# A change to a kernel

A Trainium2 kernel in raw Bass. Each change is traced through the code before it is run; then its result is given, and at the end why.

## The inputs

From the reference program:

~~~python
D_MODEL = 1024
BATCH = 1
SEQ = 512
DEPTH = 1
N_META = 16
BLOCK = 128
LEAD = BLOCK
FOX_HD = 64
FOX_HEADS = D_MODEL // FOX_HD
FOX_W = FOX_HEADS * FOX_HD
RET_HEADS = 4
RET_DK = D_MODEL // (2 * RET_HEADS)
RET_DV = 2 * RET_DK
RET_QK = RET_HEADS * RET_DK
RET_V = RET_HEADS * RET_DV
D_FF = ((8 * D_MODEL // 3 + 127) // 128) * 128
IN_SIZES = (FOX_W, FOX_W, FOX_W, FOX_HEADS, RET_QK, RET_QK, RET_V, RET_V, D_MODEL, D_MODEL)
N_IN = sum(IN_SIZES)
IN_SPLITS = [int(s) for s in np.cumsum(IN_SIZES)[:-1]]
EPS = 1e-6
GN_EPS = 1e-5
ROPE_BASE = 10000.0
FORGET_BIAS_INIT = 3.0
NEG = -1e30
_first_inputs = first_inputs
_narrow_inputs = first_inputs
CHUNK = 64
EPS_2 = 1e-5
N_BRANCH = 2
GMLP_BLOCK = 128
GMLP_WIDTH = 1024
GMLP_GROUPS = 8
GMLP_GDIM = GMLP_WIDTH // GMLP_GROUPS
SSM_INNER = 2 * D_MODEL
SSM_HEAD_DIM = 64
SSM_HEADS = SSM_INNER // SSM_HEAD_DIM
SSM_GROUPS = 4
SSM_HPG = SSM_HEADS // SSM_GROUPS
SSM_STATE = 128
SSM_CONV = 4
SSM_CHUNK = CHUNK
def setup_inputs(seed=0):
    out = dict(first_inputs(seed))
    for name, value in second_inputs(seed + 1).items():
        if name != "x":
            out[name + "_2"] = value
    for name, value in third_inputs(seed + 2).items():
        if name != "x":
            out[name + "_3"] = value
    return out
def setup_inputs(seed=0):
    import zlib
    import numpy as np
    out = dict(_drawn_inputs(seed))
    spreads = {}
    factors = {}
    for name, (base, spread) in spreads.items():
        noise = np.random.default_rng([zlib.crc32(name.encode()), seed]).standard_normal(out[name].shape)
        drawn = base * np.exp(spread * noise) if base else spread * noise
        out[name] = jnp.asarray(drawn.astype(out[name].dtype))
    for name, factor in factors.items():
        out[name] = (out[name] * factor).astype(out[name].dtype)
    return out
~~~

## The kernel

This version passes the check below. Parts that the changes do not touch are left out, as marked.

~~~python
from contextlib import ExitStack
import numpy as np
import concourse.bass as bass
from concourse import mybir
F32 = mybir.dt.float32
ALU = mybir.AluOpType
ACT = mybir.ActivationFunctionType
AX = mybir.AxisListType
P = 128
T = 512
META = 16
TM = T + META
HALF = TM // 2
NT = T // P
D = 1024
# ... lines 16 to 29 left out
def cols(buf, start, width, rows=P, row0=0):
# ... lines 31 to 55 left out
    def wait(self, n=None):
        self.eng.wait_ge(*self.sem(self.n if n is None else n))
class Product:
    def __init__(self, stream, weights, kt, slots, columns, width, ksplit=1, depth=None):
        self.stream, self.kt, self.slots, self.columns, self.width, self.ksplit = stream, kt, slots, columns, width, ksplit
# ... lines 61 to 63 left out
        self.first = stream.slots_planned
# ... lines 65 to 82 left out
        for c0, width, column in self.columns(k // self.ksplit):
# ... lines 84 to 104 left out
        self.at = 0
# ... lines 106 to 114 left out
class Kernel:
    def __init__(self, nc, ctx):
# ... lines 117 to 120 left out
        self.ps = ctx.enter_context(nc.psum_tensor("psum", [P, 8 * T], F32))
        self.ident, self.ones, self.head_ones, self.causal = (self.sb(ctx, name, P) for name in ("identity", "ones", "head_ones", "causal_mask"))
# ... lines 123 to 127 left out
        self.x_landed = [self.sems.take(16) for _ in range(KD)]
        self.gain_landed, self.tables_landed, self.constants = self.sems.take(16), self.sems.take(16 * 4), self.sems.take(1)
    def bank(self, b, width=T, rows=P, at=0):
        return self.ps[0:rows, b * T + at:b * T + at + width]
    def wide(self, b, width, rows=P):
        return self.bank(b, rows=rows) if width == T else self.ps[0:rows, b * T:(b + 2) * T].rearrange("p (h n) -> p h n", n=T)[:, :, 0:HALF]
    def sb(self, ctx, name, width, rows=P):
# ... lines 135 to 137 left out
class TileNorm:
    def __init__(self, K, X, U, gain, eps, made, width=T, bank=6):
        self.K, self.X, self.U, self.gain, self.eps, self.made, self.width, self.first_bank = K, X, U, gain, eps, made, width, bank
# ... lines 141 to 147 left out
        self.scaled = take(KD)
# ... lines 149 to 164 left out
    def tile_act(self, act, c):
        act.wait_ge(*self.made(c + 1))
        act.activation(self.u(c), self.x(c), ACT.Copy, scale=self.gain(c)).then_inc(self.unscaled.h, 1)
# ... lines 168 to 187 left out
        K, own = self.K, self.K.own_act.of(act)
        r = self.r() if self.width == T else split(self.r())
        act.wait_ge(*self.summed(1))
        own(act.activation(r, K.wide(self.first_bank, self.width), ACT.Ln, scale=1.0 / D, bias=K.eps[self.eps][:, :]))
        own.wait()
        act.activation(r, r, ACT.Exp, scale=-0.5).then_inc(self.rooted.h, 1)
class ScaledNorm(TileNorm):
# ... lines 195 to 198 left out
        self.squared, self.added, self.summed, self.rooted, self.scaled = take(KD), take(KD - 3), take(1), take(1), take(KD)
    def prime_act(self, act):
        act.activation(self.K.primed[:, :], self.K.ones[:, 0:1], ACT.Ln)
    def tile_act(self, act, c):
# ... lines 203 to 206 left out
        act.activation(self.u(c), self.x(c), ACT.Copy, scale=self.gain(c)).then_inc(self.unscaled.h, 1)
# ... lines 208 to 221 left out
    def scale_tiles_dve(self, dve, r, done):
        for c in range(KD):
            dve.wait_ge(*(self.passed(c + 1) if c < KD - 1 else done))
            dve.tensor_tensor(self.u(c), self.u(c), r, ALU.mult).then_inc(self.scaled.h, 1)
    def prepare_dve(self, dve):
        pass
class DoubleNorm(ScaledNorm):
# ... lines 229 to 236 left out
        self.squared, self.added, self.summed, self.rooted, self.scaled = take(KD), take(KD - 3), take(2), take(3), take(KD)
        self.weighed, self.gained = take(1), take(1)
# ... lines 239 to 243 left out
        K = self.K
        gains = K.column["final_norm_w_2"], K.column["norm1_g_3"]
        dve.tensor_tensor(K.gains[:, :], *(K.vectors[:, at:at + KD] for at in gains), ALU.mult).then_inc(self.gained.h, 1)
    def tile_act(self, act, c):
# ... lines 248 to 254 left out
        act.activation(self.u(c), self.x(c), ACT.Copy, scale=self.K.gains[:, c:c + 1]).then_inc(self.unscaled.h, 1)
# ... lines 256 to 274 left out
    def root_act(self, act):
        K, own, r, second = self.K, self.K.own_act.of(act), self.first_r, self.second_r
        act.wait_ge(*self.summed(1))
        own(act.activation(r, K.bank(6), ACT.Ln, scale=1.0 / D, bias=K.eps[self.eps][:, :]))
# ... lines 279 to 282 left out
        act.wait_ge(*self.weighed(1))
        own(act.activation(second, second, ACT.Ln, scale=1.0 / D, bias=K.eps[self.second_eps][:, :]))
        own.wait()
        act.activation(second, second, ACT.Exp, scale=-0.5).then_inc(self.rooted.h, 1)
    def scale_dve(self, dve, done):
        K, own, first, second = self.K, self.K.own_dve.of(dve), self.first_r, self.second_r
        dve.wait_ge(*self.rooted(1))
        dve.wait_ge(*self.summed(2))
        dve.tensor_tensor(second, second, K.bank(7), ALU.mult).then_inc(self.weighed.h, 1)
# ... lines 292 to 298 left out
class FeedForward:
    BANK = {1: 6, 2: 0, 6: 1, 3: 2, 4: 3, 5: 4, 7: 5}
    UP_ORDER, DOWN_ORDER = (1, 2, 3, 6, 5, 7, 4), (1, 2, 6, 5, 7, 3, 4)
    def __init__(self, K, X, U, up, down, norm, width=T, conv=None, out=None):
        self.K, self.X, self.U, self.up, self.down, self.norm, self.width, self.conv, self.out = K, X, U, up, down, norm, width, conv, out
# ... lines 304 to 308 left out
        self.one, self.three, self.five, self.copied = (take(self.jobs) for _ in range(4))
# ... lines 310 to 316 left out
    def work(self, at, width=None):
        return self.K.work[:, at:at + (self.H if width is None else width)]
    def hidden(self, a, part=None):
        at = a * self.width
# ... lines 321 to 332 left out
        at = self.BANK[m] * T
# ... lines 334 to 340 left out
        K = self.K
# ... lines 342 to 358 left out
        K, own = self.K, self.K.own_pool.of(pool)
        n, pairs = self.weights_of(plan, k)
        at = plan.slot_of(k) * SLOT
# ... lines 362 to 374 left out
        own = self.K.own_pool.of(pool)
# ... lines 376 to 398 left out
        K, norm, up = self.K, self.norm, self.up
# ... lines 400 to 417 left out
        K, up = self.K, plan is self.up
        n, pairs = self.weights_of(plan, k)
        first, last_part = k % plan.ksplit == 0, k % plan.ksplit == plan.ksplit - 1
# ... lines 421 to 441 left out
    def bank_free_pe(self, pe, j, m):
# ... lines 443 to 446 left out
        elif m == 1:
            pe.wait_ge(*self.copied(j))
# ... lines 449 to 454 left out
    def up_right(self, pe, g, m, p):
# ... lines 456 to 460 left out
        if g == 1:
            if m < 3:
                pe.wait_ge(*self.norm.scaled(2 * p + kt + 1))
# ... lines 464 to 472 left out
        kt, half = {1: (0, 0), 2: (1, 0), 3: (1, 1), 7: (0, 1)}[m]
# ... lines 474 to 502 left out
    def copy_act(self, act, j):
# ... lines 504 to 506 left out
        act.activation(self.m1(), self.banks(1, 1), ACT.Copy).then_inc(self.copied.h, 1)
# ... lines 508 to 537 left out
    def first_dve(self, dve):
        K, norm = self.K, self.norm
        dve.wait_ge(*norm.rooted(1))
        for c in range(KD):
            dve.wait_ge(*(self.passed(c + 1) if c < KD - 1 else self.up.done(0)))
            dve.tensor_tensor(norm.u(c), norm.u(c), norm.r(), ALU.mult).then_inc(norm.scaled.h, 1)
# ... lines 544 to 552 left out
        dve.wait_ge(*norm.scaled(KD))
# ... lines 554 to 561 left out
    def three_dve(self, dve, j, at):
        dve.wait_ge(*self.copied(j + 1))
# ... lines 564 to 567 left out
        own = self.K.own_dve.of(dve)
# ... lines 569 to 583 left out
        K, own = self.K, self.K.own_dve.of(dve)
# ... lines 585 to 592 left out
        before = [own(dve.tensor_scalar(acc[ct], raw[ct], weight[ct][0], vector(K, name_b)(channel[ct]), ALU.mult, ALU.add))
                  for ct in range(2)]
# ... lines 595 to 609 left out
        own, at, up = self.K.own_dve.of(dve), 2 * c * TM, self.up.groups
# ... lines 611 to 627 left out
        self.buf, self.width, self.top = buf, width, 0
    def put(self, width):
        at = self.top
        self.top += width
        assert self.top <= self.width, (self.top, self.width)
        return at
    def __call__(self, at, width, rows=slice(0, P)):
        return self.buf[rows, at:at + width]
    def blocks(self, at, count, stride, width, rows=slice(0, P)):
# ... lines 637 to 640 left out
    def two(self, first, second, count, stride, width, rows=slice(0, P)):
        return self.strided(first, (stride, count), (second - first, 2), (1, width), rows=rows)
def by(ap, n):
    return ap.rearrange("p (x n) -> p x n", n=n)
def same(ap, count):
    return ap.unsqueeze(1).to_broadcast([ap.shape[0], count, ap.shape[1]])
def spread(ap, width):
    return ap.unsqueeze(len(ap.shape)).to_broadcast(list(ap.shape) + [width])
def half(h):
    return slice(64 * h, 64 * h + 64)
FOX_HEADS = 16
FOX_PAIRS = FOX_HEADS // 2
# ... lines 653 to 656 left out
PAIR_UNITS = 2 * NT
# ... lines 658 to 661 left out
class FirstMixer:
    def __init__(self, K, d, tables, X, U, plans, scratch, norm):
        self.K, self.d, self.tables, self.X, self.U, self.plans, self.scratch, self.norm = K, d, tables, X, U, plans, scratch, norm
# ... lines 665 to 668 left out
    def places(self):
        A = self.A = Arena(self.K.work, WORK)
        self.q, self.k = A.put(KD * T), A.put(KD * TM)
        self.v, self.rv, self.rvm = A.put(NT * D), A.put(NT * D), A.put(D)
        self.rq, self.rk = A.put(RET_HEADS * T), A.put(RET_HEADS * TM)
        self.ga = A.put(KD * T)
# ... lines 675 to 681 stand in the diff
        self.meta_min, self.total = A.put(2 * PAIR_UNITS), A.put(2 * PAIR_UNITS)
        self.ngain, self.eps, self.b = A.put(1), A.put(1), A.put(1)
        self.stats, self.mv, self.rstd = A.put(6 * NT), A.put(2 * NT), A.put(NT)
        self.zeta = A.put(3 * RET_HEADS)
        self.um = self.ga
        self.sq, self.rr = self.ga + D, self.ga + D + 2 * TM
        self.fz, self.fm, self.fa, self.one, self.cmask = (self.rv + i * TM for i in range(5))
        self.decay, self.xi = self.vm, self.vm + T
        self.kz, self.qx, self.st = self.L, self.L + T, self.L + 2 * T
        self.R, self.yn = self.pt, self.ncb
        self.kzm = self.vbd
        self.g, self.gb = self.v, self.k
        self.hot, self.line, self.bucket = self.L, self.pt, self.ncb
    def take_signals(self):
        K = self.K
        self.s = {name: K.sems.take(n) for name, n in dict(
            line_loaded=32, line_cleared=1, line_scaled=1, line_made=2, line_copied=2, line_stored=16,
# ... lines 699 to 707 stand in the diff
    def early_sync(self, sp):
        A, S, tb = self.A, self.s, self.tables
        for k in range(3):
# ... lines 711 to 717 stand in the diff
        self.K.stream.run(sp, self.plans["fox_f"], ahead=False)
        self.plans["fox_q"].send(sp, 3)
        sp.wait_ge(*S["line_cleared"](1))
        sp.dma_start(A(self.bucket, NSA_HEADS, slice(0, BUCKETS)), self.d["rel_bias_3"]).then_inc(S["line_loaded"].h, 16)
        sp.dma_start(A(self.hot, 2 * T, slice(0, BUCKETS + 1)), tb["bucket_onehot"]).then_inc(S["line_loaded"].h, 16)
# ... lines 723 to 725 left out
        line = A(self.line, 2 * T, slice(0, NSA_HEADS)).unsqueeze(1).to_broadcast([NSA_HEADS, LINES, 2 * T])
        sp.dma_start(self.scratch, line).then_inc(S["line_stored"].h, 16)
        sp.wait_ge(*S["sums"](1))
        sp.dma_start(self.rows, A(self.sums + META, T, slice(0, FOX_HEADS))).then_inc(S["sums_stored"].h, 16)
        self.weights(sp, "fox_v")
        sp.wait_ge(*S["sums_stored"](16))
# ... lines 732 to 742 left out
        sp.wait_ge(*S["tails"](8))
# ... lines 744 to 746 left out
        sp.dma_start(A(self.zeta + 2 * RET_HEADS, RET_HEADS, slice(0, META)), tb["zeta_meta"]).then_inc(S["ret_loaded"].h, 16)
# ... lines 748 to 751 left out
    def spread_rows(self, sp, p):
        S = self.s
        for h in range(2):
            head = 2 * p + h
            if p:
                sp.wait_ge(*S["scaled"](p * PAIR_UNITS - 1 + h))
            row = self.rows[head:head + 1, :].rearrange("h t -> (h t)").partition_broadcast(P)
            sp.dma_start(self.A(self.ncb + h * T, T), row).then_inc(S["row_odd" if h else "row_even"].h, 16)
    def gpsimd(self, pool):
        A, S, U = self.A, self.s, self.U
        pool.wait_ge(*self.norm.made(KD))
        pool.memset(A(self.bucket, NSA_HEADS, slice(0, BUCKETS + 1)), NEG).then_inc(S["line_cleared"].h, 1)
        pool.memset(A(self.eps, 1), 1e-6)
        pool.memset(A(self.km, FOX_PAIRS * 2 * META), 0.0).then_inc(S["cleared"].h, 1)
        pool.wait_ge(*self.norm.scaled(KD))
        meta = U[:, 0:KD * TM].rearrange("p (k n) -> p k n", n=TM)[:, :, T:TM].unsqueeze(2).to_broadcast([P, KD, PAIR_UNITS, META])
        pool.tensor_copy(A(self.um, D).rearrange("p (k u m) -> p k u m", k=KD, u=PAIR_UNITS), meta).then_inc(S["turned_meta"].h, 1)
        pool.wait_ge(*S["v_read"](4))
        pool.wait_ge(*S["loaded"](16 * 4))
# ... lines 771 to 778 stand in the diff
            if h:
                pool.wait_ge(*S["ret_out"](h))
            pool.tensor_tensor(by(A(self.qx, T), P), by(A(self.rq + h * T, T), P), same(A(self.xi + h * P, P), NT), ALU.mult)\
                .then_inc(S["qx_ready"].h, 1)
    def tensor(self, pe):
        S = self.s
# ... lines 785 to 801 left out
        for _ in side:
# ... lines 803 to 806 left out
        K, plan = self.K, self.plans["fox_f"]
# ... lines 808 to 818 left out
        K, A, S = self.K, self.A, self.s
        rows = slice(0, BUCKETS + 1)
# ... lines 821 to 823 left out
        pe.matmul(K.bank(7, rows=NSA_HEADS), A(self.bucket, NSA_HEADS, rows), A(self.hot + part * T, T, rows), start=True, stop=True)\
          .then_inc(S["line_made"].h, 1)
    def bias_line_dve(self, dve, part):
        K, A, S = self.K, self.A, self.s
        dve.wait_ge(*S["line_made"](part + 1))
        dve.tensor_copy(A(self.line + part * T, T, slice(0, NSA_HEADS)), K.bank(7, rows=NSA_HEADS)).then_inc(S["line_copied"].h, 1)
    def meta_bias_pe(self, pe):
        K, A, S = self.K, self.A, self.s
# ... lines 832 to 845 left out
    def qk_tile_pe(self, pe, n):
        K, S, U = self.K, self.s, self.U
# ... lines 848 to 855 left out
        for kt in range(KD):
            w = plan.slot(k)[:, kt, ct * P:(ct + 1) * P]
            if n == 0:
                pe.wait_ge(*self.norm.scaled(kt + 1))
# ... lines 860 to 871 left out
        K, S = self.K, self.s
# ... lines 873 to 884 left out
        K, A, S, U, plan = self.K, self.A, self.s, self.U, self.plans["fox_v"]
        plan.wait_full(pe, k)
        first = 2 - 2 * (k % 2)
# ... lines 888 to 899 left out
    def units(self):
        return [(p, h, i) for p in range(FOX_PAIRS) for i in reversed(range(NT)) for h in range(2)]
    def column(self, u):
        p, h, i = self.units()[u]
        return PAIR_UNITS * p + 2 * i + h
    def pair_bank(self, p):
        return self.K.bank(3 + p % 2)
    def attention_pe(self, pe, side):
        K, A, S = self.K, self.A, self.s
        units = self.units()
        n = len(units)
# ... lines 911 to 915 left out
        for s in range(n + 8):
            p, rel = s // PAIR_UNITS, s % PAIR_UNITS
            more = p + 1 < FOX_PAIRS
            if s < n and s % 2 == 0:
                self.scores_pe(pe, s)
# ... lines 921 to 926 stand in the diff
                pe.wait_ge(*S["probs"](u + 1))
                if u:
                    pe.wait_ge(*S["copied"](u))
# ... lines 930 to 954 stand in the diff
        width = (i + 1) * P
        if s:
            pe.wait_ge(*S["scaled"](s))
        for c in range(0, width, HALF_BANK):
            w = min(HALF_BANK, width - c)
            for h in range(2):
                last = pe.matmul(K.bank(h, w, P, c), A(self.q + p * T + i * P, P, half(h)), A(self.k + p * TM + c, w, half(h)),
                                 start=True, stop=True)
                if c + w == width:
                    last.then_inc(S["scored"].h, 1)
    def meta_scores_pe(self, pe, p):
        K, A, S = self.K, self.A, self.s
# ... lines 967 to 973 stand in the diff
        last.then_inc(S["meta_scored"].h, 1)
    def meta_turn_pe(self, pe, p):
        K, A, S = self.K, self.A, self.s
        pe.wait_ge(*S["meta_probs"](p + 1))
        pe.wait_ge(*S["meta_biased"](min(p + 2, FOX_PAIRS)))
        pe.transpose(K.bank(5, P), A(self.mm + (p % 2) * P, P), K.ident[:, :]).then_inc(S["meta_turned"].h, 1)
    def meta_values_pe(self, pe, p):
# ... lines 981 to 995 stand in the diff
    def late_tiles(self):
        return [("ret_g", c, 16) for c in range(8)] + [("w_o_fox", c, 16) for c in range(8)] + [("gate_b1", c, 16) for c in range(8)]
    def ends(self, tiles, share, late=0):
        out, spent = [], 0
        for name, at, weight in tiles:
# ... lines 1001 to 1009 left out
    def place(self, name, at=0):
        first = dict(ret_q=0, ret_k=4, ret_v=12, gate_a1=24, ret_g=32, w_o_fox=40, gate_b1=48)[name]
# ... lines 1012 to 1022 left out
        S, plan = self.s, self.plans[name]
# ... lines 1024 to 1026 left out
        before = dict(ret_q=0, ret_k=2, gate_a1=12, ret_g=16, w_o_fox=20, gate_b1=24)[name]
        return plan.done(at // 2) if at % 2 else S["side"](before + at // 2 + 1)
    def channel_tile_pe(self, pe, name, c, src, stride):
        K, S, plan = self.K, self.s, self.plans[name]
# ... lines 1031 to 1041 left out
    def early_side_pe(self, pe):
        K, S, U = self.K, self.s, self.U
# ... lines 1044 to 1062 left out
        for k in range(4):
            plan.wait_full(pe, k)
            for part in range(3):
                place = self.place("ret_v", (k, part))
                self.side_free(pe, place)
                for t in (4,) if part == 2 else (2 * part, 2 * part + 1):
                    rows = META if t == NT else P
# ... lines 1070 to 1076 left out
        for c in range(KD):
            yield from self.channel_tile_pe(pe, "gate_a1", c, U, TM)
    def late_side_pe(self, pe):
# ... lines 1080 to 1086 stand in the diff
            yield from self.channel_tile_pe(pe, "gate_b1", c, U, TM)
    def retention_pe(self, pe):
        K, A, S = self.K, self.A, self.s
# ... lines 1090 to 1092 left out
        for h in range(RET_HEADS):
# ... lines 1094 to 1097 left out
            else:
                pe.wait_ge(*S["tails"](8))
                pe.wait_ge(*S["scaled"](64))
            for c in range(NT):
                pe.transpose(K.bank(0, P, P, c * P), A(ks + c * P, P), K.ident[:, :])
            pe.transpose(K.bank(4, P, META), A(ks + T, META), K.ident[:, :]).then_inc(S["k_turned"].h, 1)
# ... lines 1104 to 1110 left out
            else:
                pe.wait_ge(*S["copied"](64))
                pe.wait_ge(*S["tails"](8))
            pe.matmul(K.bank(2, RET_DV), A(self.kzm, P, slice(0, META)), A(self.rvm + h * RET_DV, RET_DV, slice(0, META)), start=True, stop=True)
            for c in range(NT - 1):
                last = pe.matmul(K.bank(2 + (c + 1) // 2, RET_DV, P, (c + 1) % 2 * RET_DV), A(self.kz + c * P, P),
                                 A(self.rv + c * D + h * RET_DV, RET_DV), start=True, stop=True)
            last.then_inc(S["states"].h, 1)
            self.side_until(side, (4 * h + 2) * RET_SIDE)
            pe.wait_ge(*S["decayed"](h + 1))
# ... lines 1121 to 1127 stand in the diff
                last = pe.matmul(o, A(self.qx + c * P, P), A(self.R + c * RET_DV, RET_DV), start=False, stop=True)
            last.then_inc(S["ret_out"].h, 1)
            self.side_until(side, (4 * h + 3) * RET_SIDE)
            pe.wait_ge(*S["normed"](h + 1))
            for e in range(2):
                for c in range(NT):
                    last = pe.transpose(K.bank(e, P, P, c * P), A(self.yn + c * RET_DV + e * P, P), K.ident[:, :])
            last.then_inc(S["y_back"].h, 1)
            self.side_until(side, (4 * h + 4) * RET_SIDE)
        for _ in side:
            pass
    def outputs_pe(self, pe):
        K, A, S = self.K, self.A, self.s
# ... lines 1141 to 1156 left out
    def scalar(self, act):
        K, A, S, V = self.K, self.A, self.s, self.V
        own = K.own_act.of(act)
# ... lines 1160 to 1162 left out
        for n in range(2 * KD + 1):
# ... lines 1164 to 1183 left out
            if n == 8:
                act.wait_ge(*S["cm_made"](1))
                act.activation(A(self.cm, FOX_HEADS * META), K.bank(7, FOX_HEADS * META), ACT.Copy).then_inc(S["cm_copied"].h, 1)
        for k in range(4):
# ... lines 1188 to 1191 left out
            act.activation(A(self.vm + k * 256, 256), K.bank(4 + k % 2, 256), ACT.Copy).then_inc(S["v_read"].h, 1)
# ... lines 1193 to 1195 left out
    def attention_act(self, act):
        K, A, S = self.K, self.A, self.s
        units = self.units()
        n = len(units)
        ends = self.ends(self.early_tiles(), SIDE, 3)
        for s in range(n + 8):
            p, rel = s // PAIR_UNITS, s % PAIR_UNITS
            for end, name, at in ends:
                if (end == s or s == 0 and end < 0) and name in ("ret_q", "ret_k"):
                    self.early_side_act(act, name, at)
            if 2 <= s < n + 2:
                u = s - 2
# ... lines 1208 to 1214 stand in the diff
                Ls = A(self.L + (s % 3) * T, (units[s][2] + 1) * P)
                act.wait_ge(*S["scaled"](s + 1))
                act.activation(Ls, Ls, ACT.Exp, scale=-1.0, bias=A(self.stat_min + c, 1), accum_out=A(self.stat_sum + c, 1))\
                    .then_inc(S["probs"].h, 1)
            if s >= PAIR_UNITS:
                if rel == 0:
                    mm = A(self.mm + ((p - 1) % 2) * P, P)
                    act.wait_ge(*S["meta_less"](p))
                    act.activation(mm, mm, ACT.Exp, scale=-1.0).then_inc(S["meta_probs"].h, 1)
# ... lines 1224 to 1232 stand in the diff
        for end, name, at in ends:
            assert end < n + 7
    def side_read(self, place):
        return self.s["side_read_b" if place % 2 else "side_read_a"].h, 1
    def early_side_act(self, act, name, at):
        K, A = self.K, self.A
# ... lines 1239 to 1241 left out
        if name == "ret_k":
            for h in range(2):
                last = act.activation(A(self.rk + at * TM + h * HALF, HALF), K.bank(6 + h, HALF), ACT.Copy)
# ... lines 1245 to 1257 left out
        K, A, S, V = self.K, self.A, self.s, self.V
# ... lines 1259 to 1279 left out
        K, A, S, V = self.K, self.A, self.s, self.V
# ... lines 1281 to 1291 left out
        K, A, S, V = self.K, self.A, self.s, self.V
        own = K.own_dve.of(dve)
# ... lines 1294 to 1320 left out
        K, A, S = self.K, self.A, self.s
# ... lines 1322 to 1337 left out
    def forget_sums_dve(self, dve, own):
        K, A, S = self.K, self.A, self.s
# ... lines 1340 to 1349 left out
        dve.scalar_tensor_tensor(out=by(A(self.cmask, FOX_HEADS * META, H), META), in0=same(sums[:, 0:META], FOX_HEADS), scalar=FOX_SCALE,
                                 in1=spread(K.ident[H, 0:FOX_HEADS], META), op0=ALU.mult, op1=ALU.mult).then_inc(S["cm_masked"].h, 1)
    def attention_dve(self, dve, own):
        K, A, S = self.K, self.A, self.s
        units = self.units()
# ... lines 1355 to 1359 left out
        for s in range(n + 8):
            p, rel = s // PAIR_UNITS, s % PAIR_UNITS
            if s < n:
                _, h, i = units[s]
                c, w = self.column(s), (i + 1) * P
                if i == NT - 1:
                    dve.wait_ge(*S["row_odd" if h else "row_even"](16 * (p + 1)))
                if s:
                    dve.wait_ge(*S["scaled"](s))
# ... lines 1369 to 1371 left out
                dve.wait_ge(*S["scored"](s + 1))
                if s > 2:
                    dve.wait_ge(*S["turned"](s - 2))
                dve.tensor_tensor_reduce(out=A(self.L + (s % 3) * T, w), in0=K.bank(s % 2, w), in1=A(self.ncb + h * T, w), scale=FOX_SCALE,
                                         scalar=A(self.meta_min + (p % 2) * PAIR_UNITS + 2 * i + h, 1), op0=ALU.add, op1=ALU.min,
                                         accum_out=A(self.stat_min + c, 1)).then_inc(S["scaled"].h, 1)
# ... lines 1378 to 1389 left out
    def meta_scores_dve(self, dve, own, p):
        K, A, S = self.K, self.A, self.s
        mm = A(self.mm + (p % 2) * P, P)
        dve.wait_ge(*S["meta_scored"](p + 1))
        if p > 1:
            dve.wait_ge(*S["meta_turned"](p - 1))
# ... lines 1396 to 1400 left out
        if p > 1:
            dve.wait_ge(*S["scaled"]((p - 1) * PAIR_UNITS))
        dve.tensor_reduce(A(self.meta_min + (p % 2) * PAIR_UNITS, PAIR_UNITS), by(mm, META), AX.X, ALU.min).then_inc(S["meta_least"].h, 1)
        dve.wait_ge(*S["meta_least"](p + 1))
    def meta_less_dve(self, dve, p):
        A, S = self.A, self.s
        mm = by(A(self.mm + (p % 2) * P, P), META)
        dve.wait_ge(*S["scaled"]((p + 1) * PAIR_UNITS))
        dve.tensor_tensor(mm, mm, spread(A(self.stat_min + p * PAIR_UNITS, PAIR_UNITS), META), ALU.subtract).then_inc(S["meta_less"].h, 1)
    def total_dve(self, dve, own, p):
        A, S = self.A, self.s
        total = A(self.total + (p % 2) * PAIR_UNITS, PAIR_UNITS)
        dve.wait_ge(*S["meta_probs"](p + 1))
        own(dve.tensor_reduce(total, by(A(self.mm + (p % 2) * P, P), META), AX.X, ALU.add))
        own.wait()
# ... lines 1416 to 1428 stand in the diff
        out, w, n = (A(self.rq + h * T, T), T, h) if name == "ret_q" else (A(self.rk + h * TM, TM), TM, RET_HEADS + h)
        t1, cos, sin = A(self.t1, w), A(self.cos, w), A(self.sin, w)
# ... lines 1431 to 1434 left out
        for e in range(2):
            own(dve.tensor_tensor(t1[half(1 - e)], out[half(e)], sin[half(e)], ALU.mult))
        own.wait()
        own(dve.tensor_tensor(out, out, cos, ALU.mult))
        own.wait()
        dve.tensor_tensor(out, out, t1, ALU.add).then_inc(S["roped"].h, 1)
    def retention_dve(self, dve, own):
# ... lines 1442 to 1446 left out
        for h in range(RET_HEADS):
# ... lines 1448 to 1450 left out
            dve.tensor_tensor(by(A(self.st, T), P), by(K.bank(1), P), same(A(self.decay + h * P, P), NT), ALU.mult).then_inc(S["decayed"].h, 1)
# ... lines 1452 to 1530 left out
class SecondMixer:
# ... lines 1532 to 1558 left out
    def take_signals(self):
        K = self.K
        self.s = {name: K.sems.take(n) for name, n in dict(
# ... lines 1562 to 1564 left out
            turned=16, carried=16, states=16, stated=16, rel=16, aged_raw=16, decays=16, aged=16, weighted=16, out=16, summed=16,
# ... lines 1566 to 1629 left out
    def tile_pe(self, pe, place):
# ... lines 1631 to 1647 left out
        for kt in range(KD):
            if place == 0:
                pe.wait_ge(*self.norm.scaled(kt + 1))
# ... lines 1651 to 1741 left out
    def group_pe(self, pe, g):
# ... lines 1743 to 1749 left out
        else:
            pe.wait_ge(*S["copied"](g - 1))
# ... lines 1752 to 1757 left out
    def turn_pe(self, pe, j):
# ... lines 1759 to 1762 left out
        else:
            pe.wait_ge(*S["copied"](SSM_GROUPS))
# ... lines 1765 to 1767 left out
        last.then_inc(S["turned"].h, 1)
# ... lines 1769 to 1814 left out
    def proj_b_pe(self, pe):
        K, A, S, plan = self.K, self.A, self.s, self.plans["w_proj_b"]
        for g in range(KD // 2):
            for part in range(2):
                u = 2 * g + part
                plan.wait_full(pe, u)
                for ct in range(2):
# ... lines 1822 to 1824 left out
                    for kt in range(KD):
                        a = part * KD + kt
                        if g == 0 and ct == 0:
                            pe.wait_ge(*S["scaled"](a + 1))
# ... lines 1829 to 1850 left out
    def relative_pool(self, pool, j):
# ... lines 1852 to 1860 left out
        last.then_inc(S["rel"].h, 1)
    def weight_pool(self, pool, j):
# ... lines 1863 to 1867 left out
        pool.tensor_tensor(seg, seg, same(A(self.cbm + (j // 4) * T, T), 2), ALU.mult).then_inc(S["weighted"].h, 1)
    def scalar(self, act):
# ... lines 1870 to 1884 left out
        for g in range(SSM_GROUPS):
# ... lines 1886 to 1888 left out
            act.activation(A(self.bt + g * T, T), K.bank(self.group_banks(g)[0]), ACT.Copy).then_inc(S["copied"].h, 1)
# ... lines 1890 to 1948 left out
    def decays_act(self, act, j):
        A, S = self.A, self.s
        at = (j % 2) * 2 * T
        act.wait_ge(*S["rel"](j + 1))
# ... lines 1953 to 1978 left out
    def group_root_act(self, act, own, g):
# ... lines 1980 to 1982 left out
        if g > 1:
            act.wait_ge(*S["scaled"](4 * (g - 1)))
# ... lines 1985 to 2222 left out
class ThirdMixer:
# ... lines 2224 to 2270 left out
    def take_signals(self):
        K = self.K
        self.s = {name: K.sems.take(n) for name, n in dict(
# ... lines 2274 to 2281 left out
            scored=64, scaled=64, probs=64, turned=64, copied=64, weighed=64, tails=8, y_turned=4, y_copied=4,
            c_scored=4, c_biased=4, c_probs=4, c_turned=4, c_copied=4, c_weighed=4, c_tail=4).items()}
    def take_scan_signals(self):
        K = self.K
        self.z = {name: K.sems.take(n) for name, n in dict(
# ... lines 2287 to 2291 left out
            scaled=4, shifted=4, out=4, out_even=4).items()}
# ... lines 2293 to 2520 left out
    def units(self):
        return [(i, jj, j, g, br) for i in range(NT) for jj in range(2) for j in (2 * jj, 2 * jj + 1)
                for g in range(NSA_GROUPS) for br in range(2)]
    def attention_pe(self, pe):
        K, A, S = self.K, self.A, self.s
        units = self.units()
# ... lines 2527 to 2531 left out
        for s in range(n + 3):
            if s < n:
                i, _, j, g, br = units[s]
# ... lines 2535 to 2546 left out
            if s >= 3:
                u = s - 3
                i, _, j, g, br = units[u]
# ... lines 2550 to 2582 left out
    def turn_y_pe(self, pe, x):
        K, A, S = self.K, self.A, self.s
        pe.wait_ge(*S["tails"](2 * x + 2))
        pe.wait_ge(*(S["y_copied"](x) if x else S["kk_rooted"](4)))
        for f in range(NT):
            last = pe.transpose(K.bank(7, P, P, f * P), A(self.yacc + x * T + f * P, P), K.ident[:, :])
        last.then_inc(S["y_turned"].h, 1)
# ... lines 2590 to 2716 left out
    def attention_act(self, act):
        K, A, S = self.K, self.A, self.s
        units = self.units()
# ... lines 2720 to 2876 left out
    def attention_dve(self, dve, own):
        K, A, S = self.K, self.A, self.s
        units = self.units()
# ... lines 2880 to 2882 left out
        for s in range(n + 3):
            if s < n:
                i, _, j, g, br = units[s]
# ... lines 2886 to 2916 left out
    def compressed_tail_dve(self, dve, own, x):
        K, A, S = self.K, self.A, self.s
        i = x
        total, scale = A(self.cmp_stat + 8, 8), A(self.cmp_stat + 16, 8)
# ... lines 2921 to 2929 left out
        dve.tensor_tensor(by(A(self.yacc + i * T, T), HEAD), by(K.bank(6), HEAD), spread(scale, HEAD), ALU.mult).then_inc(S["c_tail"].h, 1)
    def tail_dve(self, dve, own, group):
        K, A, S = self.K, self.A, self.s
        i, jj, _, _, _ = self.units()[group * 8]
        scale = A(self.tail, 8)
        dve.wait_ge(*S["weighed"](group * 8 + 8))
# ... lines 2936 to 2951 left out
        last.then_inc(S["tails"].h, 1)
# ... lines 2953 to 2956 left out
    def scan_pool(self, pool):
# ... lines 2958 to 2960 left out
        pool.wait_ge(*S["vbd_ready"](8))
# ... lines 2962 to 2987 left out
    def scan_pe(self, pe):
# ... lines 2989 to 3006 left out
        pe.wait_ge(*S["copied"](64))
        pe.wait_ge(*S["tails"](8))
# ... lines 3009 to 3119 left out
        for t in N:
# ... lines 3121 to 3124 left out
            for h, c, e in self.pairs():
                at = (b + 1 + h) * T + c * P
                right = A.strided(self.v + t * T + (h * NT + c) * CHUNK, (self.an - self.v, 2), (1, CHUNK), rows=half(e))
                last = pe.matmul(K.ps[half(e), at:at + P], at_inv(t)(h * NT + c, e), right, start=True, stop=True,
                                 skip_group_check=True)
# ... lines 3130 to 3260 left out
    def centre_pe(self, pe, t):
        Z = self.z
        pe.wait_ge(*Z["y_copied"](t + 1))
        pe.wait_ge(*(Z["scaled"](t - 1) if t > 1 else Z["y_copied"](3)))
# ... lines 3265 to 3274 left out
    def scan_act(self, act):
# ... lines 3276 to 3278 left out
        def copy(dst, src, name):
            act.activation(dst, src, ACT.Copy).then_inc(Z[name].h, 1)
# ... lines 3281 to 3341 left out
    def scan_dve(self, dve):
# ... lines 3343 to 3413 left out
        for t in N:
            y = A(self.st + t * T, T)
            dve.wait_ge(*Z["inverse"](t + 1))
            dve.scalar_tensor_tensor(out=y, in0=K.bank(4 + t % 2), scalar=V("ln_x_w_3")(t), in1=self.scale(t), op0=ALU.mult, op1=ALU.mult)\
               .then_inc(Z["scaled"].h, 1)
            dve.wait_ge(*S["bonus_ready"](t + 1))
            dve.wait_ge(*Z["scaled"](t + 1))
# ... lines 3421 to 3442 left out
def pair(second):
# ... lines 3444 to 3506 left out
def three_blocks_kernel(nc, d, tables, columns, scratch, sums, out):
    with ExitStack() as ctx:
# ... lines 3509 to 3537 left out
        def _(sp):
# ... lines 3539 to 3547 left out
        def _(pool):
# ... lines 3549 to 3560 left out
        def _(pe):
# ... lines 3562 to 3570 left out
        def _(act):
# ... lines 3572 to 3585 left out
        def _(dve):
# ... lines 3587 to 3595 left out
def shape_tables():
    f = np.float32
    t = {"ident": np.eye(P, dtype=f), "head_ones": np.kron(np.eye(2, dtype=f), np.ones((64, 64), f))}
# ... lines 3599 to 3605 stand in the diff
    n = np.maximum(d_, 0)
    large = 16 + (np.log(np.maximum(n, 1).astype(f) / f(16)) / f(np.log(128 / 16)) * f(16)).astype(np.int32)
    bucket = np.where(d_ < 0, BUCKETS, np.where(n < 16, n, np.minimum(large, BUCKETS - 1)))
    t["bucket_onehot"] = (np.arange(BUCKETS + 1)[:, None] == bucket[None, :]).astype(f)
    t["cmp_seen"] = (a[:, None] >= CMP_BLOCK - 1).astype(f)
# ... lines 3611 to 3615 left out
    t["chunk_masks"] = np.tile(np.concatenate(masks, axis=1), (2, 1)).astype(f)
    t["starts64"] = np.broadcast_to(np.arange(T) % CHUNK != 0, (P, T)).astype(f)
# ... lines 3618 to 3660 left out
~~~

## The check

Each version is built for the chip and then run in the instruction-level simulator with its race detector on. The run must end, and the outputs must be finite and agree with the reference within bounds. A version can fail by a data race, a semaphore race, a deadlock, NaN or inf, wrong values, a read of memory that it has not written, or a refusal by the build. The simulator fills memory that was never written with NaN and refuses most reads of bytes that still belong to an earlier tile.

## Change 1, to the kernel above

~~~diff
--- before.py
+++ after.py
@@ -675,7 +675,7 @@
         self.cos, self.sin, self.t1 = A.put(TM), A.put(TM), A.put(TM)
         self.vm = A.put(D)
         self.L, self.pt, self.ncb = A.put(3 * T), A.put(2 * T), A.put(2 * T)
-        self.vbd, self.own_block = A.put(T), A.put(T)
+        self.vbd, self.own_head, self.factors = A.put(P), A.put(P), A.put(T)
         self.km, self.sums, self.cm = A.put(FOX_PAIRS * 2 * META), A.put(TM), A.put(FOX_HEADS * META)
         self.mm, self.mt = A.put(2 * P), A.put(2 * P)
         self.stat_min, self.stat_sum = A.put(PAIR_UNITS * FOX_PAIRS), A.put(PAIR_UNITS * FOX_PAIRS)
@@ -699,9 +699,9 @@
             loaded=16 * 4, ret_loaded=16 * 4, cleared=1, turned_meta=1,
             zs=1, ups=1, folded=1, exps=1, logs=1, sums=1, cm_masked=1, cm_made=1, cm_copied=1,
             qk_done=8, squared=16, summed=16, rooted=16, tile_read=16, km_ready=16, v_read=4,
-            scored=64, scaled=64, probs=64, turned=64, copied=64, weighed=64,
+            scored=64, scaled=64, probs=64, turned=64, copied=64, weighed=32,
             meta_scored=8, meta_biased=8, meta_least=8, meta_less=8, meta_probs=8, meta_turned=8, meta_copied=8, vbd_ready=8, weighed_all=8,
-            sums_stored=16, row_even=16 * FOX_PAIRS, row_odd=16 * FOX_PAIRS, tails=8, y_turned=8, y_ready=8,
+            sums_stored=16, row_even=16 * FOX_PAIRS, row_odd=16 * FOX_PAIRS, tails=8, inverted=8, factors_spread=8, factors_copied=8,
             side=28, side_read_a=28, side_read_b=28, roped=8, ga_open=8,
             k_turned=4, k_scaled=4, ret_scored=4, decayed=4, qx_ready=4, states=4, stated=4, ret_out=4, deviated=4, rooted_ret=4,
             normed=4, y_back=4, gated=4, out_first=8, merged=8, weighed_b=8, added=8).items()}
@@ -711,7 +711,7 @@
             self.plans["fox_q"].send(sp, k)
         sp.wait_ge(*self.norm.made(KD))
         sp.dma_start(A(self.b, 1, slice(0, FOX_HEADS)), self.d["b_forget"][0].rearrange("(h a) -> h a", a=1)).then_inc(S["loaded"].h, 16)
-        for at, name, width in ((self.cos, "rope_cos", TM), (self.sin, "rope_sin", TM), (self.own_block, "own_block", T)):
+        for at, name, width in ((self.cos, "rope_cos", TM), (self.sin, "rope_sin", TM), (self.own_head, "own_head", P)):
             sp.dma_start(A(at, width), tb[name]).then_inc(S["loaded"].h, 16)
     def sync(self, sp):
         A, S, tb = self.A, self.s, self.tables
@@ -771,8 +771,7 @@
         for p in range(FOX_PAIRS):
             if p:
                 pool.wait_ge(*S["weighed_all"](p))
-            pool.tensor_tensor(by(A(self.vbd, T), P), same(A(self.vm + p * P, P), NT), by(A(self.own_block, T), P), ALU.mult)\
-                .then_inc(S["vbd_ready"].h, 1)
+            pool.tensor_tensor(A(self.vbd, P), A(self.vm + p * P, P), A(self.own_head, P), ALU.mult).then_inc(S["vbd_ready"].h, 1)
         pool.wait_ge(*S["ret_loaded"](16 * 4))
         pool.wait_ge(*S["roped"](RET_HEADS))
         for h in range(RET_HEADS):
@@ -921,6 +920,8 @@
             self.side_until(side, (s + 4) * SIDE)
             if more and rel == 6:
                 self.meta_scores_pe(pe, p + 1)
+            if s % 2 == 0 and 4 <= s < n + 4:
+                self.weigh_pe(pe, s - 4)
             if 2 <= s < n + 2:
                 u = s - 2
                 i = units[u][2]
@@ -930,25 +931,23 @@
                 for t in range(i + 1):
                     last = pe.transpose(K.bank(2, P, P, t * P), A(self.L + (u % 3) * T + t * P, P), K.ident[:, :])
                 last.then_inc(S["turned"].h, 1)
-            if 3 <= s < n + 3:
-                u = s - 3
-                pair, h, i = units[u]
-                pe.wait_ge(*S["copied"](u + 1))
-                if u % PAIR_UNITS == 0 and pair > 1:
-                    pe.wait_ge(*S["tails"](pair - 1))
-                at = (2 * i + h) * 64
-                for t in range(i + 1):
-                    last = pe.matmul(self.pair_bank(pair)[:, at:at + 64], A(self.pt + (u % 2) * T + t * P, P),
-                                     A(self.v + t * D + (2 * pair + h) * 64, 64), start=u % PAIR_UNITS == 0 and t == 0, stop=False,
-                                     skip_group_check=True)
-                last.then_inc(S["weighed"].h, 1)
             if s >= PAIR_UNITS:
                 if rel == 1:
                     self.meta_turn_pe(pe, p - 1)
                 if rel == 3:
                     self.meta_values_pe(pe, p - 1)
-                if rel == 5:
-                    self.turn_y_pe(pe, p - 1)
+                    self.spread_factors_pe(pe, p - 1)
+    def weigh_pe(self, pe, first):
+        A, S = self.A, self.s
+        pair, _, i = self.units()[first]
+        pe.wait_ge(*S["copied"](first + 2))
+        if first % PAIR_UNITS == 0 and pair > 1:
+            pe.wait_ge(*S["tails"](pair - 1))
+        for t in range(i + 1):
+            for h in range(2):
+                last = pe.matmul(self.pair_bank(pair)[half(h), i * P:(i + 1) * P], A(self.v + t * D + (2 * pair + h) * 64, 64),
+                                 A(self.pt + h * T + t * P, P), start=first % PAIR_UNITS == 0 and t == 0, stop=False, skip_group_check=True)
+        last.then_inc(S["weighed"].h, 1)
     def scores_pe(self, pe, s):
         K, A, S = self.K, self.A, self.s
         p, _, i = self.units()[s]
@@ -967,7 +966,7 @@
         if p == 1:
             pe.wait_ge(*S["meta_biased"](1))
         elif p > 1:
-            pe.wait_ge(*S["y_ready"](p - 1))
+            pe.wait_ge(*S["factors_copied"](p - 1))
         for i in range(NT):
             last = pe.matmul(K.bank(5, 2 * META, P, i * 2 * META), A(self.q + p * T + i * P, P), A(self.km + p * 2 * META, 2 * META),
                              start=True, stop=True)
@@ -981,15 +980,20 @@
         A, S = self.A, self.s
         pe.wait_ge(*S["meta_copied"](p + 1))
         pe.wait_ge(*S["vbd_ready"](p + 1))
-        pe.matmul(self.pair_bank(p), A(self.mt + (p % 2) * P, P), A(self.vbd, T), start=False, stop=True, skip_group_check=True)\
-            .then_inc(S["weighed_all"].h, 1)
-    def turn_y_pe(self, pe, p):
-        K, A, S = self.K, self.A, self.s
-        pe.wait_ge(*S["tails"](p + 1))
+        for i in range(NT):
+            rows = slice(32 * i, 32 * i + 32)
+            last = pe.matmul(self.pair_bank(p)[:, i * P:(i + 1) * P], A(self.vbd, P, rows), A(self.mt + (p % 2) * P, P, rows),
+                             start=False, stop=True, skip_group_check=True)
+        last.then_inc(S["weighed_all"].h, 1)
+    def spread_factors_pe(self, pe, p):
+        K, A, S = self.K, self.A, self.s
+        pe.wait_ge(*S["inverted"](p + 1))
         pe.wait_ge(*S["meta_copied"](p + 1))
-        for t in range(NT):
-            last = pe.transpose(K.bank(5, P, P, t * P), A(self.q + p * T + t * P, P), K.ident[:, :])
-        last.then_inc(S["y_turned"].h, 1)
+        for i in range(NT):
+            for h in range(2):
+                column = A(self.total + (p % 2) * PAIR_UNITS + 2 * i + h, 1).to_broadcast([P, 64])
+                last = pe.matmul(K.bank(5, P, P, i * P)[half(h)], column, K.ident[:, :], start=True, stop=True)
+        last.then_inc(S["factors_spread"].h, 1)
     def early_tiles(self):
         return [("ret_q", h, 16) for h in range(4)] + [("ret_k", h, 16) for h in range(4)] \
             + [("ret_v", (k, part), (16, 16, 8)[part]) for k in range(4) for part in range(3)] + [("gate_a1", c, 16) for c in range(8)]
@@ -1080,7 +1084,7 @@
         U, S = self.U, self.s
         for c in range(KD):
             yield from self.channel_tile_pe(pe, "ret_g", c, U, TM)
-        pe.wait_ge(*S["y_ready"](8))
+        pe.wait_ge(*S["tails"](8))
         for c in range(KD):
             yield from self.channel_tile_pe(pe, "w_o_fox", c, self.A(self.q, KD * T), T)
         for c in range(KD):
@@ -1121,7 +1125,7 @@
             pe.wait_ge(*S["stated"](h + 1))
             pe.wait_ge(*S["qx_ready"](h + 1))
             if h == 0:
-                pe.wait_ge(*S["y_ready"](8))
+                pe.wait_ge(*S["factors_copied"](8))
             for c in range(NT):
                 o = K.bank(4 + c // 2, RET_DV, P, c % 2 * RET_DV)
                 pe.matmul(o, A(self.st + c * P, P), A(self.rv + c * D + h * RET_DV, RET_DV), start=True, stop=False)
@@ -1208,7 +1212,7 @@
                 i = units[u][2]
                 act.wait_ge(*S["turned"](u + 1))
                 if u > 1:
-                    act.wait_ge(*S["weighed"](u - 1))
+                    act.wait_ge(*S["weighed"](u // 2))
                 act.activation(A(self.pt + (u % 2) * T, (i + 1) * P), K.bank(2, (i + 1) * P), ACT.Copy).then_inc(S["copied"].h, 1)
             if s < n:
                 c = self.column(s)
@@ -1224,9 +1228,11 @@
                 if rel == 1:
                     act.wait_ge(*S["meta_turned"](p))
                     act.activation(A(self.mt + ((p - 1) % 2) * P, P), K.bank(5, P), ACT.Copy).then_inc(S["meta_copied"].h, 1)
-                if rel == 5:
-                    act.wait_ge(*S["y_turned"](p))
-                    act.activation(A(self.q + (p - 1) * T, T), K.bank(5), ACT.Copy).then_inc(S["y_ready"].h, 1)
+                if rel == 3:
+                    act.wait_ge(*S["factors_spread"](p))
+                    if p > 1:
+                        act.wait_ge(*S["tails"](p - 1))
+                    act.activation(A(self.factors, T), K.bank(5), ACT.Copy).then_inc(S["factors_copied"].h, 1)
             for end, name, at in ends:
                 if (end == s or s == 0 and end < 0) and name not in ("ret_q", "ret_k"):
                     self.early_side_act(act, name, at)
@@ -1416,13 +1422,12 @@
         dve.wait_ge(*S["probs"]((p + 1) * PAIR_UNITS))
         own(dve.tensor_tensor(total, total, A(self.stat_sum + p * PAIR_UNITS, PAIR_UNITS), ALU.add))
         own.wait()
-        own(dve.reciprocal(total, total))
-        own.wait()
+        dve.reciprocal(total, total).then_inc(S["inverted"].h, 1)
     def tail_dve(self, dve, p):
         A, S = self.A, self.s
         dve.wait_ge(*S["weighed_all"](p + 1))
-        dve.tensor_tensor(by(A(self.q + p * T, T), 64), by(self.pair_bank(p), 64),
-                          spread(A(self.total + (p % 2) * PAIR_UNITS, PAIR_UNITS), 64), ALU.mult).then_inc(S["tails"].h, 1)
+        dve.wait_ge(*S["factors_copied"](p + 1))
+        dve.tensor_tensor(A(self.q + p * T, T), self.pair_bank(p), A(self.factors, T), ALU.mult).then_inc(S["tails"].h, 1)
     def rope_dve(self, dve, own, name, h):
         K, A, S = self.K, self.A, self.s
         place = self.place(name, h)
@@ -3599,7 +3604,7 @@
     t["head_centre"] = np.eye(P, dtype=f) - t["head_ones"] / f(64)
     a = np.arange(P)
     t["causal"] = np.where(a[None, :] <= a[:, None], 0, -NEG).astype(f)
-    t["own_block"] = (a[:, None] // META == np.arange(T)[None, :] // 64).astype(f)
+    t["own_head"] = (a[:, None] // META % 2 == a[None, :] // 64).astype(f)
     t["causal01"] = (a[None, :] >= a[:, None]).astype(f)
     t["starts"] = np.broadcast_to(np.arange(T) % P != 0, (P, T)).astype(f)
     d_ = 511 - np.arange(2 * T)
~~~

### Trace

1. Hunks in order.
   - Arena: `vbd` shrinks from T to P columns, `own_block` becomes `own_head` (P), and `factors` (T) is new.
   - Signals: `weighed` goes from 64 to 32. `y_turned` and `y_ready` go. `inverted`, `factors_spread` and `factors_copied` come, 8 each.
   - Loads: `own_head` replaces `own_block`.
   - Pool: `vbd` is one [128,128] product.
   - PE: `weigh_pe` handles a pair of units at even s. `spread_factors_pe` runs at rel 3, and `turn_y_pe` goes.
   - `meta_scores_pe` waits on `factors_copied`.
   - `meta_values_pe` becomes four K=32 matmuls.
   - `late_side_pe` waits `tails(8)`. `retention_pe` waits `factors_copied(8)`.
   - ACT: the `weighed` threshold changes, and a factors copy from bank 5 replaces the y copy.
   - DVE: the reciprocal signals `inverted`, and the tail multiplies the bank by `factors`.
   - Tables: `own_head` is [128,128].

2. Space and loads. Before: 512+512=1024 columns. After: 128+128+512=768. The arena shrinks. `kzm` aliases `vbd` and the printed read is P=128 columns wide, which fits. `loaded` still gets b plus three tables, 4×16=64, against `S["loaded"](16 * 4)`. `own_head` lands before the pool reads it.

3. Unit order. `PAIR_UNITS = 2 * NT` is 8, n=64, and the loop runs s=0..71. Within a pair the units are (i=3,h=0),(3,1),(2,0)...(0,1), so u%2 equals h. `weigh_pe(first)` reads `pt + h * T`, the slots that copies `first` and `first+1` filled. It waits `copied(first + 2)`. Calls: s=4→0, s=34→30, s=66→62. That is 32 calls and matches `weighed=32`.

4. Does reuse of `pt` race or lock up? ACT copy u waits `weighed(u // 2)`. u=2 and u=3 wait for 1, u=4 for 2, u=63 for 31. Each is exactly the group that read the slot. On PE at s=4 the weighing of 0,1 comes before the transpose of u=2, and needs `copied(2)`, whose transpose was issued at s=3. No cycle here.

5. Weighing values. Stationary is v [128 keys, 64 channels], moving is pt [128 keys, 128 queries], and the output is channels half(h) × queries of tile i. `start` is true at i=3, t=0 for both h. The halves are different quadrants, so neither clears the other. Later tiles i=2..0 find clear bits and overwrite, then add for t>0. Last weighing of pair p-1: first=8p-2, at s=8p+2, before `meta_values_pe` at s=8p+3. The first of pair p is at s=8p+4 and waits `tails(pair-1)`, the tail of the pair that last held that bank. Sound.

6. Factors. `column` is a [128,1] value with step 0 over 64 stationary columns, and the moving operand is the identity: out[m,n]=total[n]. Placing it at half(h), columns i*P, gives the factor of head h for every query of tile i, which is the layout of the weighed bank. Each product is a single matmul with start and stop; data already written is not touched by clearing bits. The tail's result is [channel, query], what the removed transpose gave `w_o_fox`.

7. Bank 5 order. `spread_factors_pe` waits `meta_copied(p+1)`. Next `meta_scores_pe(q)`, q>1, waits `factors_copied(q-1)`: at s=14, q=2, value 1, issued by ACT at s=11. For the last pair, `meta_turn_pe(7)` at s=65 has no direct wait on `factors_copied(7)`. It waits `meta_probs(8)`, which needs `meta_less(8)` from DVE. DVE's tail of pair 6 waited `factors_copied(7)` itself. The placement of the tail call is in lines left out. ACT also issued that copy at s=59, ahead of the meta exponential, in its strict FIFO. Nothing printed shows a fault.

8. Is `factors` or `total` overwritten early? ACT copy number p waits `tails(p-1)`, so the single `factors` buffer is free. `total` alternates by p%2, and its rewrite two pairs later follows on DVE a tail that waited on the PE read through `factors_copied`. Closed.

9. Does the new wait on `inverted` lock up? PE waits for it at s=8p+3, when scores through unit 8p+3 have been issued. The total must be called by rel 3 on DVE, and the tail only after the score of rel 3, because ACT's factors copy follows `scaled(8p+4)`. The calls are in lines 1378-1389, left out; the removed turn at rel 5 required the tail by rel 5. Undecided by the printed lines.

10. Meta values. `vbd` row r=16u+m keeps channels where u%2 equals c//64. Rows 32i..32i+31 are units 2i and 2i+1, matching `mt` rows for tile i. The arithmetic is right: each query tile receives the meta term of both heads in their own channel halves.

11. How do these four matmuls sit in the array? `rows = slice(32 * i, 32 * i + 32)` on both operands gives start partitions 0, 32, 64, 96, so four different row tiles. Every output is `self.pair_bank(p)[:, i*P:(i+1)*P]`: all 128 partitions, 128 fp32 columns, one bank (3 for p=0, 4 for p=1, 4 for p=7). The Trainium skill, in its TensorE page, states that matmuls on distinct row groups run concurrently, starting about 4 ns apart. Its PSUM page states that different row tiles may not access one PSUM bank at once, that software must order them, and that such writes into one bank × quadrant were measured to raise a collision at 4 or more fp32 columns. Here there are 128 columns and all four quadrants coincide.

12. Does anything separate them? The loop issues i=0..3 back to back; only `last` increments `weighed_all`, and no wait stands between. Disjoint columns do not help, since a collision is by bank and quadrant. By contrast `scores_pe` uses half(h) row tiles but sends them to `K.bank(h...)`, two banks, and in the scan's printed matmul the half(e) rows go to half(e) partitions, other quadrants. `weigh_pe` and `spread_factors_pe` use K=128, with halves only in the output. The removed single matmul of K=128 had no such exposure. The hazard stands from p=0 at s=11.

13. Remaining waits. `late_side_pe` waits `tails(8)`, the new final writer of q. Retention waits `tails(8)` for bank 4 and `factors_copied(8)` for bank 5. Both match.

14. Weighing. Values, slots and signals hold on the printed lines. The fault that stands is the four row tiles writing one bank unordered in `meta_values_pe`, met at the first pair on every run. The forecast is a PSUM bank conflict, with the remaining doubt being whether the simulator models concurrent row tiles and where the hidden DVE calls stand.

Verdict before the run: it fails with a data race (chance of passing: 42 in 100).

### Result

The version failed with a data race.

~~~text
PsumBankConflict: PSUM bank conflict (core 0): PE WRITE(psum) and the earlier PE WRITE(psum) both use PSUM bank 3, partitions 0-31, and nothing orders them: the earlier instruction is PE instruction #1482 and engine PE is only synchronized with PE instructions through #1470. PSUM collision: two Tensor Engine matmuls from different row tiles (stationary operands at SBUF partitions 0 and 32, tiling mode 32x128) write the same PSUM bank quadrant (partitions 0-127 and 0-127) without ordering. The PE array runs different row tiles of one tiling mode concurrently; on trn2 this is NRT error 1004 (PSUM_COLLISION) at 4 or more fp32 columns per matmul and silently wrong sums at 1-2 columns.
Prior Instruction I-4367 :  PE Matmult wait:S[stage_signal_79]>=1 out=[dt.float32@psum_set+1536:[[4096, 128], [1, 128]]] in=[dt.float32@work_set+34048:[[35200, 32], [1, 128]], dt.float32@work_set+31984:[[35200, 32], [1, 128]]] start_tensor_calc=False stop_tensor_calc=True tile_size=(32, 128) tile_position=(0, 0) 
Current Instruction I-4368 :  PE Matmult out=[dt.float32@psum_set+1664:[[4096, 128], [1, 128]]] in=[dt.float32@work_set+1160448:[[35200, 32], [1, 128]], dt.float32@work_set+1158384:[[35200, 32], [1, 128]]] start_tensor_calc=False stop_tensor_calc=True tile_size=(32, 128) tile_position=(32, 0) 
~~~

## Trying a fix

Steps 11 and 12 already found this: I-4367 and I-4368 are passes i=0 and i=1 of `meta_values_pe`, row tiles 0 and 32, both in bank 3 at pair 0. A repair must make each pass wait for the previous one's completion. `factors_spread` can count these, leaving `weighed_all` per pair.

~~~diff
--- before.py
+++ after.py
@@ -702,5 +702,5 @@
             scored=64, scaled=64, probs=64, turned=64, copied=64, weighed=32,
             meta_scored=8, meta_biased=8, meta_least=8, meta_less=8, meta_probs=8, meta_turned=8, meta_copied=8, vbd_ready=8, weighed_all=8,
-            sums_stored=16, row_even=16 * FOX_PAIRS, row_odd=16 * FOX_PAIRS, tails=8, inverted=8, factors_spread=8, factors_copied=8,
+            sums_stored=16, row_even=16 * FOX_PAIRS, row_odd=16 * FOX_PAIRS, tails=8, inverted=8, factors_spread=8 * NT, factors_copied=8,
             side=28, side_read_a=28, side_read_b=28, roped=8, ga_open=8,
             k_turned=4, k_scaled=4, ret_scored=4, decayed=4, qx_ready=4, states=4, stated=4, ret_out=4, deviated=4, rooted_ret=4,
@@ -983,4 +983,7 @@
         for i in range(NT):
             rows = slice(32 * i, 32 * i + 32)
+            if i:
+                last.then_inc(S["factors_spread"].h, 1)
+                pe.wait_ge(*S["factors_spread"](NT * p + i))
             last = pe.matmul(self.pair_bank(p)[:, i * P:(i + 1) * P], A(self.vbd, P, rows), A(self.mt + (p % 2) * P, P, rows),
                              start=False, stop=True, skip_group_check=True)
@@ -1230,5 +1233,5 @@
                     act.activation(A(self.mt + ((p - 1) % 2) * P, P), K.bank(5, P), ACT.Copy).then_inc(S["meta_copied"].h, 1)
                 if rel == 3:
-                    act.wait_ge(*S["factors_spread"](p))
+                    act.wait_ge(*S["factors_spread"](NT * p))
                     if p > 1:
                         act.wait_ge(*S["tails"](p - 1))
~~~

Each later row tile now starts after the previous one completed. Per pair `factors_spread` rises by three value passes and one spread, so 32 in all, and ACT waits for 4, 8, up to 32. No semaphore is added and PE waits only on work already issued. The remaining risk is the hidden placement of the DVE total and tail calls, where a deadlock on `inverted` may have been masked by the collision. Chance of passing: 76 in 100.

The patched version passed the check.

The pass confirms that completion waits between the row tiles remove the conflict, and that no second fault showed, the feared deadlock on `inverted` included; the patched version was not run on a chip. The patch cures the fault. It gives up the overlap of the four passes in `meta_values_pe`, and `factors_spread` now counts two kinds of work. The halves in `weigh_pe` differ only in output partitions and need no such wait. The text before the patch says that a repair must make each pass wait, which is too strong: a single matmul over all 128 rows, as before the change, or outputs in different banks would also meet the rule.

## Why change 1 failed

The deciding rule is in the Trainium skill's PSUM page: different row tiles may not write one bank × quadrant at the same time, and software must order them. Disjoint columns do not help. Before the change, one matmul with K=128 added the whole meta term, so there was a single row tile and nothing to order.

A chip would be harmed: the page reports error 1004 measured at 4 or more fp32 columns per matmul, and here there are 128.

The trace in hindsight. The verdict before the run was right, and its cause is the reported one. Steps 11 and 12 decided it.

The result settles the doubt in step 14 on whether the simulator models concurrent row tiles: it does. Steps 7 and 9 left the placement of the DVE total and tail calls open, since those lines are left out. The patched version keeps the `inverted` and `factors_copied` waits and ran to the end, so in the simulator these waits neither lock up nor race; the failing run itself stopped earlier.

To carry over. When matmuls of one tiling mode read slices of their operands that start in different row tiles, of 32 or 64 rows, check that their outputs fall in different PSUM banks or quadrants, or are ordered by a wait or an explicit drain; disjoint columns of one bank are not enough.
